# A change to a kernel

A Trainium2 kernel in Tile. Each change is traced through the code before it is run; then its result is given, and at the end why.

## The inputs

From the reference program:

~~~python
D_MODEL = 1024
BATCH = 1
SEQ = 256
DEPTH = 2
N_BRANCHES = 4
BRANCH_WIDTH = D_MODEL // N_BRANCHES
MOBA_HEADS = 4
MOBA_HEAD_DIM = BRANCH_WIDTH // MOBA_HEADS
MOBA_BLOCK = 256
MOBA_TOPK = 3
Q_BLOCK = 128
CONV_WIDTH = 3
POOL_WINDOWS = (2, 4, 8, 16)
POOL_GROUP = BRANCH_WIDTH // len(POOL_WINDOWS)
DIFF_HEADS = 4
DIFF_V_DIM = BRANCH_WIDTH // DIFF_HEADS
DIFF_QK_DIM = DIFF_V_DIM // 2
REL_BUCKETS = 32
REL_MAX_DIST = 128
N_ATTN_HEADS = MOBA_HEADS + DIFF_HEADS
N_MIX_SLICES = 10
W_IN_WIDTH = N_MIX_SLICES * BRANCH_WIDTH + N_BRANCHES * D_MODEL
D_FF_DENSE = 2816
N_EXPERTS = 8
TOP_K_EXPERTS = 2
D_FF_EXPERT = 3584
N_DENSE = (DEPTH + 1) // 2
N_MOE = DEPTH // 2
RMS_EPS = 1e-6
SUBLN_EPS = 1e-5
NEG_INF = -1e30
kernel_name = "hybrid_moba_conv_pool_diffattn_moe"
_drawn_inputs = setup_inputs
def setup_inputs(seed: int = 0) -> dict:
    key = jax.random.key(seed)
    ks = jax.random.split(key, 20)
    def nrm(k, shape, scale):
        return jax.random.normal(k, shape, jnp.float32) * scale
    return {
        "x": nrm(ks[0], (BATCH, SEQ, D_MODEL), 1.0),
        "bias_table": nrm(ks[1], (REL_BUCKETS, N_ATTN_HEADS), 0.5),
        "mix_norm_g": 1.0 + nrm(ks[2], (DEPTH, D_MODEL), 0.05),
        "w_in": nrm(ks[3], (DEPTH, D_MODEL, W_IN_WIDTH), D_MODEL ** -0.5),
        "conv_w": nrm(ks[4], (DEPTH, CONV_WIDTH, BRANCH_WIDTH), CONV_WIDTH ** -0.5),
        "pool_w": nrm(ks[5], (DEPTH, len(POOL_WINDOWS), POOL_GROUP, POOL_GROUP), POOL_GROUP ** -0.5),
        "pool_scale": 1.0 + nrm(ks[6], (DEPTH, BRANCH_WIDTH), 0.1),
        "diff_lambda": nrm(ks[7], (DEPTH, 4, DIFF_QK_DIM), 0.1),
        "diff_subln_g": 1.0 + nrm(ks[8], (DEPTH, DIFF_V_DIM), 0.05),
        "branch_proj": nrm(ks[9], (DEPTH, N_BRANCHES, BRANCH_WIDTH, D_MODEL), BRANCH_WIDTH ** -0.5),
        "w_out": nrm(ks[10], (DEPTH, D_MODEL, D_MODEL), D_MODEL ** -0.5),
        "ffn_norm_g": 1.0 + nrm(ks[11], (DEPTH, D_MODEL), 0.05),
        "dense_w1": nrm(ks[12], (N_DENSE, D_MODEL, D_FF_DENSE), D_MODEL ** -0.5),
        "dense_w3": nrm(ks[13], (N_DENSE, D_MODEL, D_FF_DENSE), D_MODEL ** -0.5),
        "dense_w2": nrm(ks[14], (N_DENSE, D_FF_DENSE, D_MODEL), D_FF_DENSE ** -0.5),
        "moe_router": nrm(ks[15], (N_MOE, D_MODEL, N_EXPERTS), D_MODEL ** -0.5),
        "moe_w1": nrm(ks[16], (N_MOE, N_EXPERTS, D_MODEL, D_FF_EXPERT), D_MODEL ** -0.5),
        "moe_w3": nrm(ks[17], (N_MOE, N_EXPERTS, D_MODEL, D_FF_EXPERT), D_MODEL ** -0.5),
        "moe_w2": nrm(ks[18], (N_MOE, N_EXPERTS, D_FF_EXPERT, D_MODEL), D_FF_EXPERT ** -0.5),
        "final_norm_g": 1.0 + nrm(ks[19], (D_MODEL,), 0.05),
    }
def setup_inputs(seed=0):
    import zlib
    import numpy as np
    out = dict(_drawn_inputs(seed))
    spreads = {}
    factors = {}
    for name, (base, spread) in spreads.items():
        noise = np.random.default_rng([zlib.crc32(name.encode()), seed]).standard_normal(out[name].shape)
        drawn = base * np.exp(spread * noise) if base else spread * noise
        out[name] = __import__('jax').numpy.asarray(drawn.astype(out[name].dtype))
    for name, factor in factors.items():
        out[name] = (out[name] * factor).astype(out[name].dtype)
    return out
~~~

## The kernel

This version passes the check below. Parts that the changes do not touch are left out, as marked.

~~~python
import math
from contextlib import ExitStack
import numpy as np
import concourse.bass as bass
import concourse.tile as tile
from concourse import mybir
F32 = mybir.dt.float32
F32R = mybir.dt.float32r
BF16 = mybir.dt.bfloat16
I32 = mybir.dt.int32
U32 = mybir.dt.uint32
AF = mybir.ActivationFunctionType
# ... lines 13 to 16 left out
P = 128
D = 1024
S = 256
KC = D // P
NT = S // P
# ... lines 22 to 24 left out
NE = 8
# ... lines 26 to 29 left out
NEG = -1e30
RMS_EPS = 1e-6
SUBLN_EPS = 1e-5
LAM_INIT = [0.8 - 0.6 * math.exp(-0.3 * i) for i in range(DEPTH)]
EXT = 384
# ... lines 35 to 41 stand in the diff
NMIX = M_CNT + 2 * S
def _consts():
    c = np.zeros((P, NCONST), np.float32)
    c[:, C_U:C_U + P] = np.triu(np.ones((P, P)), 1)
    c[:, C_IOTA:C_IOTA + P] = np.arange(1, P + 1)
# ... lines 47 to 56 left out
def _buckets():
# ... lines 58 to 61 left out
    b = np.where(n < ex, n, np.minimum(large, NBUCKET - 1))
    oh = np.zeros((NBUCKET + 1, EXT), np.float32)
    for m in range(EXT):
        dist = 255 - m
# ... lines 66 to 73 stand in the diff
        self.nsplit = 0
        self.ntake = 0
    def load(self, n=1):
        for _ in range(n):
# ... lines 78 to 110 stand in the diff
    def ahead(self, n, parts=1):
        while self.nsplit < min(self.ntake + n, len(self.specs)):
            self.split(parts)
    def take(self, look=2, parts=1):
        self.ahead(1 + look, parts)
        r = self.made[self.ntake]
        self.made[self.ntake] = None
        self.ntake += 1
        return r
def trunk(tc, x, bias_table, mix_norm_g, w_in, conv_w, pool_w, pool_scale, diff_lambda, diff_subln_g,
          branch_proj, w_out, ffn_norm_g, dense_w1, dense_w3, dense_w2, moe_router, moe_w1, moe_w3,
          moe_w2, final_norm_g, identity, consts, mconsts, onehot, out):
    nc = tc.nc
    ctx = ExitStack()
    with ctx:
        ctx.enter_context(tc.manual_schedule())
        cp = ctx.enter_context(tc.tile_pool(name="cp", bufs=1))
        prec = ctx.enter_context(ExitStack())
        pre = prec.enter_context(tc.tile_pool(name="pre", bufs=1, side="right"))
        dp = ctx.enter_context(tc.tile_pool(name="dp", bufs=1, space=DRAM))
        ps = ctx.enter_context(tc.tile_pool(name="ps", bufs=4, space=PSUM))
        rawp = ctx.enter_context(tc.tile_pool(name="rawp", bufs=RAW_BUFS))
        spl = ctx.enter_context(tc.tile_pool(name="spl", bufs=SPLIT_BUFS))
        np_ = ctx.enter_context(tc.tile_pool(name="np", bufs=2))
        hp = ctx.enter_context(tc.tile_pool(name="hp", bufs=1))
        sm = ctx.enter_context(tc.tile_pool(name="sm", bufs=4))
        def wk(name="wk"):
            return ps.tile([P, 512], F32, name=name, tag="wk")
        def acc(name="acc"):
            return ps.tile([P, 512], F32, name=name, tag="acc")
        mm = nc.tensor.matmul
        def mm3(o, lhs, rhs, first, last):
            mm(o, lhsT=lhs[0], rhs=rhs[0], start=first, stop=False)
            mm(o, lhsT=lhs[0], rhs=rhs[1], start=False, stop=False)
            mm(o, lhsT=lhs[1], rhs=rhs[0], start=False, stop=last)
        def copy_act(o, i):
            nc.scalar.copy(out=o, in_=i)
        xs = cp.tile([P, NT, D], F32, name="xs")
# ... lines 149 to 155 left out
        specs = []
        for l in range(DEPTH):
            specs += [win_spec(l, mix_cols[n]) for n in mix_names]
            for b in branch_order:
                gates = [win_spec(l, 10 * BW + b * D + j * 256) for j in range(4)]
                proj = [branch_proj[l, b].rearrange("(k p) n -> p k n", p=P)]
                specs += proj + gates if b == branch_order[-1] else gates + proj
            wo = w_out[l].rearrange("(k p) n -> p k n", p=P)
            specs += [wo[:, 4 * k:4 * k + 4, n * 512:(n + 1) * 512] for n in range(2) for k in range(2)]
            if l % 2 == 0:
                j = l // 2
                up = [[w[j].rearrange("(k p) n -> p k n", p=P)[:, :, u * 256:(u + 1) * 256] for u in range(FF // 256)]
                      for w in (dense_w1, dense_w3)]
                dn = [dense_w2[j, u * 256:(u + 1) * 256, :].rearrange("(k p) n -> p k n", p=P) for u in range(FF // 256)]
                for u in range(FF // 256 + 1):
                    if u < FF // 256:
# ... lines 172 to 178 stand in the diff
        onesb = cp.tile([P, P], BF16, name="onesb")
        nc.vector.memset(onesb, 1.0)
        warm = cp.tile([P, 8], F32, name="warm")
# ... lines 182 to 190 stand in the diff
        tab = pre.tile([NBUCKET + 1, 8], F32, name="tab")
        pw = pre.tile([P, DEPTH, 2, 64], F32, name="pw")
        dl = pre.tile([P, DEPTH, 4, 32], F32, name="dl")
        rt = cp.tile([P, KC, NE], F32, name="rt")
        def small_loads(oh):
# ... lines 196 to 203 left out
            nc.gpsimd.dma_start(out=dl.rearrange("p l m d -> p (l m d)"),
                                in_=diff_lambda.rearrange("l m d -> (l m d)").partition_broadcast(P))
# ... lines 206 to 211 left out
        upperb = cp.tile([P, P], BF16, name="upperb")
        upad = pre.tile([P, 2, 2 + S], F32, name="upad")
        nc.vector.memset(upad, 0.0)
        ppad = pre.tile([P, 2, 16 + S], F32, name="ppad")
        nc.vector.memset(ppad, 0.0)
        vecs = cp.tile([P, 50], F32, name="vecs")
        sg = cp.tile([P, DEPTH], F32, name="sg")
        neglam = cp.tile([P, DEPTH], F32, name="neglam")
        bias = pre.tile([P, 8, S], F32, name="bias")
        def new_ss():
            return sm.tile([P, 2], F32, name="ss", tag="ss")
        def split_pair(pool, shape, tag, bufs=None):
            return (pool.tile(shape, F32R, name=tag + "h", tag=tag + "h", bufs=bufs),
                    pool.tile(shape, F32R, name=tag + "l", tag=tag + "l", bufs=bufs))
        def keep_warm(n):
# ... lines 227 to 232 stand in the diff
                                 accum_out=ss[:, n:n + 1])
            if n == 0:
                nc.vector.tensor_scalar_add(ss[:, 0:1], ss[:, 0:1], D * RMS_EPS)
        def rstd(ss, r=None):
            v = sm.tile([P, 1], F32, name="v", tag="v")
            nc.vector.tensor_scalar(out=v, in0=ss[:, 1:2], scalar1=ss[:, 0:1], scalar2=1.0 / D, op0=ALU.add,
                                    op1=ALU.mult)
            if r is None:
                r = sm.tile([P, 1], F32, name="r", tag="r")
            nc.gpsimd.tensor_tensor(out=r, in0=v, in1=mhalf[:, 0:1], op=ALU.pow)
# ... lines 243 to 249 stand in the diff
            pt = wk("pt")
            for k in range(4):
                c = slice((4 * b + k) * P, (4 * b + k + 1) * P)
                mm(pt[:, k * P:(k + 1) * P], lhsT=xs[:, t, c], rhs=dg, start=True, stop=True)
            return pt
        def residual(t, n, pt):
            o = xs[:, t, n * 512:(n + 1) * 512]
            nc.vector.tensor_add(o, o, pt)
        class Norm:
            def __init__(self, row, tag):
                self.row = row
                self.hT = split_pair(hp, [P, KC, S], tag)
                self.ss = [new_ss() for _ in range(NT)]
                self.dg = [None] * NT
                self.h = {}
            def part(self, t, n):
                sumsq(t, n, self.ss[t])
                if n == 0:
                    return []
                self.dg[t] = norm_head(self.ss[t])[1]
                return [(5, lambda: self.high(t, 0)), (6, lambda: self.high(t, 1))]
            def part_of(self, t, b):
                return slice(None), slice(4 * b, 4 * b + 4), slice(t * P, (t + 1) * P)
            def high(self, t, b):
                pt = norm_rows(t, self.dg[t], b)
                g = vecs[:, self.row + 4 * b:self.row + 4 * b + 4].unsqueeze(2).to_broadcast([P, 4, P])
                h = pre.tile([P, 4, P], F32, name="h32", tag="h32", bufs=4)
                nc.vector.tensor_mul(h, pt.rearrange("p (k t) -> p k t", k=4), g)
                copy_act(self.hT[0][self.part_of(t, b)], h)
                self.h[t, b] = h
            def low(self, t, b):
                o = self.part_of(t, b)
                nc.vector.tensor_sub(self.hT[1][o], self.h.pop((t, b)), self.hT[0][o])
# ... lines 283 to 346 left out
        def mixer(l, mx, hT, mtag):
# ... lines 348 to 368 left out
            def scores(q, k, os_, kk, c, h):
                maps = len(os_)
                rs = sm.tile([P, 2, 2], F32, name="rs", tag="rs")
# ... lines 372 to 374 left out
                cols = ((0, P, P), (P, P + S, 0))
# ... lines 376 to 380 left out
                for m in range(maps):
                    lg = mx.tile([P, P + S], F32, name="lg", tag="lg", bufs=2)
                    for t, (c0, c1, b0) in enumerate(cols):
                        nc.vector.tensor_tensor_reduce(out=lg[:, c0:c1], in0=pts[m][:, c0:c1], in1=bias[:, h, b0:S],
                                                       scale=-1.0, scalar=3.0e38, op0=ALU.add, op1=ALU.min,
# ... lines 386 to 413 left out
            def a_V(h):
# ... lines 415 to 422 left out
                hi, lo = y[0]
# ... lines 424 to 460 left out
                    on = mx.tile([P, 512], F32, name="on", tag="s2")
# ... lines 462 to 466 left out
            def d_NT():
# ... lines 468 to 474 left out
                hi, lo = [z.rearrange("p c s -> p (c s)") for z in y[3]]
# ... lines 476 to 496 left out
            def pool_mm():
# ... lines 498 to 504 left out
                hi, lo = y[2]
                for c in range(2):
                    sc = vecs[:, 44 + 2 * l + c:45 + 2 * l + c]
# ... lines 508 to 520 left out
            def step():
# ... lines 522 to 549 left out
            for name in mix_names:
# ... lines 551 to 556 left out
                else:
# ... lines 558 to 572 left out
                    else:
                        u[name] = mx.tile([P, 2, S], F32, name=name, tag=name)
                        sc = {"qa": 64 ** -0.5, "qd": 32 ** -0.5}.get(name, 1.0)
# ... lines 576 to 630 left out
            def merged(j):
                dst, hi, lo = mg_at(mg, j), mg_at(mT[0], j), mg_at(mT[1], j)
# ... lines 633 to 676 left out
        def dense_ffn(fp, hT, nxt):
# ... lines 678 to 688 left out
            def down(i, w, t, n):
                c = slice(t * P, (t + 1) * P)
                f = slice(n * 512, (n + 1) * 512)
                gp = gT[i]
                for k in range(2):
                    mm3(ya[t][n], (gp[0][:, k, c], gp[1][:, k, c]), (w[0][:, k, f], w[1][:, k, f]),
                        i == 0 and k == 0, i == NU - 1 and k == 1)
            for i in range(NU):
# ... lines 697 to 708 left out
                if 0 < i < NU - 1:
                    w = st.take(0)
                    for t in range(NT):
                        for n in range(2):
                            down(i - 1, w, t, n)
                    st.ahead(3)
            wl = [st.take(0), st.take(0)]
            for n in range(2):
                for q in range(2):
                    down(NU - 2 + q, wl[q], 0, n)
                residual(0, n, ya[0][n])
                nxt.part(0, n)
            for q in range(2):
                down(NU - 2 + q, wl[q], 1, 0)
            residual(1, 0, ya[1][0])
            nxt.part(1, 0)
            down(NU - 2, wl[0], 1, 1)
            nxt.high(0, 0)
            nxt.high(0, 1)
            down(NU - 1, wl[1], 1, 1)
            nxt.close(1, 1, ya[1][1])
            nxt.last(st.ahead)
# ... lines 731 to 737 stand in the diff
                self.lp = sm.tile([P, NT, NE], F32, name="lp", tag="lp", **one)
                self.lg = sm.tile([P, NT, NE], F32, name="lgr", tag="lgr", **one)
                self.m8 = sm.tile([P, NT, 8], F32, name="m8", tag="m8", **one)
                self.i8 = sm.tile([P, NT, 8], U32, name="i8", tag="i8", **one)
                self.fi = sm.tile([P, NT, 2], F32, name="fi", tag="fi", **one)
                self.oh = [sm.tile([P, NT, NE], F32, name=f"oh{q}", tag=f"oh{q}", **one) for q in range(2)]
                self.mkb = sm.tile([P, NT, NE], BF16, name="mkb", tag="mkb", **one)
# ... lines 745 to 760 stand in the diff
                    c = slice((4 * n + k) * P, (4 * n + k + 1) * P)
                    nc.tensor.transpose(pt[:, k * P:(k + 1) * P], xs[:, t, c], ident)
                xT = self.mp.tile([P, 4, P], F32, name="xT", tag="g", bufs=2)
                for q in range(2):
                    copy_act(xT[:, 2 * q:2 * q + 2, :], pt[:, q * S:(q + 1) * S].rearrange("p (k t) -> p k t", k=2))
                self.xT = xT
            def logits(self, t, n):
                pl = wk("pl")
                for k in range(4):
                    mm(pl[:, 0:NE], lhsT=self.xT[:, k, :], rhs=rt[:, 4 * n + k, :], start=k == 0, stop=k == 3)
                if n == 0:
                    nc.vector.tensor_copy(out=self.lp[:, t, :], in_=pl[:, 0:NE])
                else:
                    nc.vector.tensor_add(self.lg[:, t, :], pl[:, 0:NE], self.lp[:, t, :])
# ... lines 775 to 782 left out
            def place(self, t):
                pp = wk("pp")
                for q in range(t):
                    mm(pp[:, 0:NE], lhsT=onesb, rhs=self.mkb[:, q, :], start=q == 0, stop=False)
                mm(pp[:, 0:NE], lhsT=upperb, rhs=self.mkb[:, t, :], start=t == 0, stop=True)
                return pp
            def placed(self, t, pp):
                nc.vector.scalar_tensor_tensor(out=self.po[:, t, :], in0=pp[:, 0:NE], scalar=1.0,
# ... lines 791 to 797 stand in the diff
                                                scalar1=float(base), scalar2=self.po[:, t, e:e + 1], op0=ALU.add,
                                                op1=ALU.is_equal)
                return self.sel
            def part(self, t, n):
                sumsq(t, n, self.ss[t])
                if n == 0:
                    return [(2, lambda: self.turn(t, 0)), (4, lambda: self.logits(t, 0))]
# ... lines 805 to 817 stand in the diff
                self.part(t, n)
            def last(self, ahead):
                t = NT - 1
# ... lines 821 to 836 stand in the diff
            select = route.select
            def s_(name, shape, dt=F32):
                return sm.tile(shape, dt, name=name, tag=name, bufs=1)
            gt = s_("gt", [P, NT, NE])
            ci = s_("ci", [P, 1], I32)
            def gates():
                de = s_("de", [P, NT, 1])
                nc.vector.tensor_sub(de, m8[:, :, 1:2], m8[:, :, 0:1])
                nc.vector.tensor_mul(de, de, route.r.unsqueeze(2))
# ... lines 846 to 852 left out
                for t in range(NT):
                    nc.vector.tensor_scalar_mul(gt[:, t, :], oh[0][:, t, :], w0[:, t, :])
                    nc.vector.scalar_tensor_tensor(out=gt[:, t, :], in0=oh[1][:, t, :], scalar=w1[:, t, :],
                                                   in1=gt[:, t, :], op0=ALU.mult, op1=ALU.add)
                pp = wk("pc")
                for t in range(NT):
                    mm(pp[:, 0:NE], lhsT=onesb, rhs=route.mkb[:, t, :], start=t == 0, stop=t == NT - 1)
                cf = s_("cf", [P, 1])
                nc.vector.tensor_reduce(out=cf, in_=pp[:, 0:NE], axis=AX.X, op=ALU.max)
                nc.vector.tensor_copy(out=ci, in_=cf)
# ... lines 863 to 888 stand in the diff
                c = slice(q * P, (q + 1) * P)
                for z in range(2):
                    w = mst.take()
                    for k in range(4):
                        kk = 4 * z + k
                        mm3(pt, (xg[z][:, 0, k, c], xg[z][:, 1, k, c]), (w[0][:, k, :], w[1][:, k, :]),
                            kk == 0, kk == KC - 1)
                return pt
            def swi(pa, pb):
                g = mp.tile([P, 512], F32, name="g", tag="g", bufs=2)
# ... lines 899 to 901 left out
            def g_T(g):
                pt = wk("gt")
                for q in range(4):
                    nc.tensor.transpose(pt[:, q * P:(q + 1) * P], g[:, q * P:(q + 1) * P], ident)
                gp = split_pair(mp, [P, 512], "gT", bufs=2)
                copy_act(gp[0], pt)
                nc.vector.tensor_sub(gp[1], pt, gp[0])
                return gp
            def down(yp, gp, i, w, z, ns=range(2)):
                for k in range(2):
                    q = 2 * z + k
                    c = slice(q * P, (q + 1) * P)
                    for n in ns:
                        f = slice(n * 512, (n + 1) * 512)
                        mm3(yp[n], (gp[0][:, c], gp[1][:, c]), (w[0][:, k, f], w[1][:, k, f]),
                            i == 0 and q == 0, i == NB - 1 and q == 3)
            def y_split(ys, yp, n):
                f = slice(n * 512, (n + 1) * 512)
                copy_act(ys[0][:, f], yp[n])
                nc.vector.tensor_sub(ys[1][:, f], yp[n], ys[0][:, f])
            def new_y():
                return split_pair(mp, [P, D], "ys", bufs=1)
            def scatter(e, ys, sT, n, then=None):
                f = slice(n * 512, (n + 1) * 512)
                for t in range(NT):
                    pt = wk("sc")
                    mm(pt, lhsT=sT[:, t, :], rhs=ys[0][:, f], start=True, stop=False)
                    mm(pt, lhsT=sT[:, t, :], rhs=ys[1][:, f], start=False, stop=True)
                    o = xs[:, t, f]
                    nc.vector.scalar_tensor_tensor(out=o, in0=pt, scalar=gt[:, t, e:e + 1], in1=o,
                                                   op0=ALU.mult, op1=ALU.add)
                    if then is not None:
# ... lines 934 to 940 stand in the diff
            pend = None
            for e in range(NE):
                for i in range(NB):
                    if i == 0:
                        yps[e] = [acc("y0"), acc("y1")]
                    pa = up(xg, e % 2)
                    if e == 0 and i == 0:
                        gates()
                    if prev is not None:
                        gp = g_T(prev[2])
                    pb = up(xg, e % 2)
                    g = swi(pa, pb)
                    if e % 2 == 0 and i == 1:
                        sT[e], sT[e + 1] = sel_T(sel, 0), sel_T(sel, 1)
                    if e % 2 == 1 and i == NB - 2 and e + 1 < NE:
                        sel = select((e + 1, e + 2), 0)
                    if e % 2 == 1 and i == NB - 1 and e + 1 < NE:
                        xg = gather(sel)
                    if pend is not None and i == 2:
# ... lines 960 to 971 stand in the diff
                            for n in range(2):
# ... lines 973 to 985 stand in the diff
                for b in range(2):
# ... lines 987 to 1003 stand in the diff
                            for k in range(4):
                                mm(pt, lhsT=xo[:, 4 * z + k, :], rhs=wv[:, k, :], start=z == 0 and k == 0,
                                   stop=z == 1 and k == 3)
                        ab.append(pt)
                    g = swi(*ab)
                    pt = wk("gt")
                    for q in range(4):
                        nc.tensor.transpose(pt[:, q * P:(q + 1) * P], g[:, q * P:(q + 1) * P], ident)
# ... lines 1012 to 1018 stand in the diff
                        for n in range(2):
                            f = slice(n * 512, (n + 1) * 512)
                            pt = wk("yo")
                            for k in range(2):
                                q = 2 * z + k
                                mm(pt, lhsT=go[:, q * P:(q + 1) * P], rhs=wv[:, k, f], start=k == 0, stop=k == 1)
# ... lines 1025 to 1028 left out
                for t in range(NT):
                    for n in range(2):
                        f = slice(n * 512, (n + 1) * 512)
                        pt = wk("sc")
                        mm(pt, lhsT=so[:, t * P:(t + 1) * P], rhs=yo[:, f], start=True, stop=True)
                        o = xs[:, t, f]
                        nc.vector.scalar_tensor_tensor(out=o, in0=pt, scalar=gt[:, t, e:e + 1], in1=o,
                                                       op0=ALU.mult, op1=ALU.add)
            top = nc.values_load(ci[0:1, 0:1], min_val=0, max_val=S)
# ... lines 1038 to 1055 stand in the diff
            here, there = tags[l % 2], tags[1 - l % 2]
            with tc.tile_pool(name=f"mx{l}", bufs=1) as mx:
                mT = mixer(l, mx, nxt.hT, there)
            j = l // 2
            if l % 2 == 0:
                with tc.tile_pool(name=f"fp{l}", bufs=1) as fp:
                    nxt = Norm(16 + 8 * l, here)
                    out_proj(mT, nxt, st, st.ahead)
                    hT = nxt.hT
                    nxt = Norm(8 * (l + 1), there)
                    dense_ffn(fp, hT, nxt)
            else:
# ... lines 1068 to 1075 stand in the diff
                    for n in range(len(work) + 1):
                        if n < len(work):
                            e, i = work[n]
                            for w_ in (moe_w1, moe_w3):
                                wv = w_[j, e].rearrange("(k p) n -> p k n", p=P)
                                msp += [wv[:, 4 * z:4 * z + 4, i * 512:(i + 1) * 512] for z in range(2)]
# ... lines 1082 to 1104 stand in the diff
def kernel(**inputs):
    import concourse.bacc as _bacc
    from concourse.bass_utils import run_bass_kernel_spmd as _run
    nc = _bacc.Bacc("TRN2", target_bir_lowering=False, num_devices=1)
    arrays, args = {}, []
    named = [(n, np.ascontiguousarray(inputs[n])) for n in _INS] + [("identity", np.eye(P, dtype=np.float32)), ("consts", _consts()), ("mconsts", _mixer_consts()), ("onehot", _buckets())]
    for name, a in named:
        arrays[f"in_{name}_dram"] = a
        args.append(nc.dram_tensor(f"in_{name}_dram", a.shape, mybir.dt.from_np(a.dtype), kind="ExternalInput").ap())
    args.append(nc.dram_tensor("out_0_dram", (1, S, D), F32, kind="ExternalOutput").ap())
# ... lines 1115 to 1118 left out
~~~

## The check

Each version is built for the chip and then run in the instruction-level simulator with its race detector on. The run must end, and the outputs must be finite and agree with the reference within bounds. A version can fail by a data race, a semaphore race, a deadlock, NaN or inf, wrong values, a read of memory that it has not written, or a refusal by the build. The simulator fills memory that was never written with NaN and refuses most reads of bytes that still belong to an earlier tile. Tile gives a tile its slot at its first write; tiles of one tag take their slots in the order in which the code first writes them, while other ready work may be reordered; a deadlock over slots is found when the kernel is built.

## Change 1, to the kernel above

~~~diff
--- before.py
+++ after.py
@@ -35,7 +35,8 @@
 WARM = 36
 RAW_BUFS = 3
 SPLIT_BUFS = 3
-RAW2_BUFS = 7
+RAW2_BUFS = 8
+FINE = 8
 C_U, C_IOTA, C_I8 = 0, 128, 256
 NCONST = 264
 M_J, M_CNT = 0, 128
@@ -66,8 +67,8 @@
         oh[b[dist] if dist >= 0 else NBUCKET, m] = 1.0
     return oh
 class Stream:
-    def __init__(self, nc, split_pool, specs, raws):
-        self.nc, self.sp, self.specs, self.raws = nc, split_pool, specs, raws
+    def __init__(self, nc, split_pool, specs, raws, fine=0):
+        self.nc, self.sp, self.specs, self.raws, self.fine = nc, split_pool, specs, raws, len(specs) - fine
         self.made = []
         self.open = None
         self.nraw = 0
@@ -78,33 +79,45 @@
             if self.nraw == len(self.specs):
                 return
             ap = self.specs[self.nraw]
-            pool = self.raws[self.nraw % len(self.raws)]
-            a, b = ap.shape[1], ap.shape[2]
-            t = pool.tile([P, 2048], F32, name="raw", tag="raw")
-            self.nc.sync.dma_start(out=t.rearrange("p (a b) -> p a b", a=a), in_=ap)
+            pool, tag = self.raws[self.nraw % len(self.raws)]
+            a = ap.shape[1]
+            t = pool.tile([P, 2048], F32, name="raw", tag=tag)
+            tv = t.rearrange("p (a b) -> p a b", a=a)
+            step = 1 if self.nraw >= self.fine else a
+            for q in range(0, a, step):
+                self.nc.sync.dma_start(out=tv[:, q:q + step, :], in_=ap[:, q:q + step, :])
             self.made.append((t, a))
             self.nraw += 1
-    def begin(self, parts=1):
-        if self.open is not None or self.nsplit == len(self.specs):
-            return
+    def start(self, parts):
         t, a = self.made[self.nsplit]
         hi = self.sp.tile([P, 2048], F32R, name="whi", tag="whi")
         lo = self.sp.tile([P, 2048], F32R, name="wlo", tag="wlo")
         n = 2048 // parts
-        cols = [slice(q * n, (q + 1) * n) for q in range(parts)]
-        for c in cols:
-            self.nc.scalar.copy(out=hi[:, c], in_=t[:, c])
-        self.open = t, a, hi, lo, cols
+        self.open = t, a, hi, lo, [slice(q * n, (q + 1) * n) for q in range(parts)]
+    def high(self, q):
+        t, a, hi, lo, cols = self.open
+        self.nc.scalar.copy(out=hi[:, cols[q]], in_=t[:, cols[q]])
+    def low(self, q):
+        t, a, hi, lo, cols = self.open
+        self.nc.vector.tensor_sub(lo[:, cols[q]], t[:, cols[q]], hi[:, cols[q]])
+    def done(self):
+        t, a, hi, lo, cols = self.open
+        self.open = None
+        self.made[self.nsplit] = (hi.rearrange("p (a b) -> p a b", a=a), lo.rearrange("p (a b) -> p a b", a=a))
+        self.nsplit += 1
+        self.load(self.nsplit + len(self.raws) - self.nraw)
+    def begin(self, parts=1):
+        if self.open is not None or self.nsplit == len(self.specs):
+            return
+        self.start(4 if self.nsplit >= self.fine else parts)
+        for q in range(len(self.open[4])):
+            self.high(q)
     def finish(self):
         if self.open is None:
             return
-        t, a, hi, lo, cols = self.open
-        self.open = None
-        for c in cols:
-            self.nc.vector.tensor_sub(lo[:, c], t[:, c], hi[:, c])
-        self.made[self.nsplit] = (hi.rearrange("p (a b) -> p a b", a=a), lo.rearrange("p (a b) -> p a b", a=a))
-        self.nsplit += 1
-        self.load(self.nsplit + len(self.raws) - self.nraw)
+        for q in range(len(self.open[4])):
+            self.low(q)
+        self.done()
     def split(self, parts=1):
         self.begin(parts)
         self.finish()
@@ -172,7 +185,7 @@
                         specs += [up[0][u], up[1][u]]
                     if u > 0:
                         specs.append(dn[u - 1])
-        st = Stream(nc, spl, specs, [rawp] * RAW_BUFS)
+        st = Stream(nc, spl, specs, [(rawp, "raw")] * RAW_BUFS)
         cst = cp.tile([P, NCONST], F32, name="cst")
         mhalf = cp.tile([P, 8], F32, name="mhalf")
         nc.vector.memset(mhalf, -0.5)
@@ -182,9 +195,10 @@
         nc.scalar.activation(out=warm, in_=mhalf, func=AF.Square)
         ident = cp.tile([P, P], F32, name="ident")
         nc.sync.dma_start(out=ident, in_=identity)
-        vrow = pre.tile([P, P], F32, name="vrow")
+        vrow = cp.tile([40, P], F32, name="vrow")
         nc.sync.dma_start(out=vrow[0:16, :], in_=mix_norm_g.rearrange("l (k p) -> (l k) p", p=P))
         nc.sync.dma_start(out=vrow[16:32, :], in_=ffn_norm_g.rearrange("l (k p) -> (l k) p", p=P))
+        nc.sync.dma_start(out=vrow[32:40, :], in_=final_norm_g.rearrange("(k p) -> k p", p=P))
         st.load(RAW_BUFS)
         vrow2 = pre.tile([18, P], F32, name="vrow2")
         cmx = pre.tile([P, NMIX], F32, name="cmx")
@@ -227,6 +241,10 @@
             pt = wk("kw")
             for _ in range(n):
                 mm(pt[:, 0:P], lhsT=onesb, rhs=onesb, start=True, stop=True)
+        def spread(row, pt):
+            for k in range(4):
+                mm(pt[:, k * P:(k + 1) * P], lhsT=ident[0:40, row + k:row + k + 1].to_broadcast([40, P]), rhs=vrow,
+                   start=True, stop=True)
         def sumsq(t, n, ss):
             junk = np_.tile([P, 512], BF16, name="junk", tag="junk", bufs=1)
             nc.scalar.activation(out=junk, in_=xs[:, t, n * 512:(n + 1) * 512], func=AF.Square,
@@ -243,7 +261,7 @@
             return r
         def norm_head(ss):
             r = rstd(ss)
-            dg = np_.tile([P, P], F32, name="dg", tag="dg")
+            dg = pre.tile([P, P], F32, name="dg", tag="dg", bufs=2)
             nc.vector.tensor_scalar_mul(dg, ident, r)
             return r, dg
         def norm_rows(t, dg, b):
@@ -731,7 +749,7 @@
         class Route:
             def __init__(self, l, mp, gb, tag):
                 self.mp, self.gb = mp, gb
-                self.hn = split_pair(hp, [P, NT, D], tag)
+                self.hn = hp.tile([P, NT, D], F32, name="hn", tag=tag + "h")
                 self.ss = [new_ss() for _ in range(NT)]
                 one = dict(bufs=1)
                 self.r = sm.tile([P, NT], F32, name="rr", tag="rr", **one)
@@ -745,16 +763,10 @@
                 self.po = sm.tile([P, NT, NE], F32, name="po", tag="po", **one)
                 self.sel = None
             def rows(self, t):
-                xn = self.mp.tile([P, D], F32, name="xn", tag=("ysh", "ysl")[t])
                 for n in range(2):
                     f = slice(n * 512, (n + 1) * 512)
-                    nc.vector.scalar_tensor_tensor(out=xn[:, f], in0=xs[:, t, f], scalar=self.r[:, t:t + 1],
-                                                   in1=self.gb[:, f], op0=ALU.mult, op1=ALU.mult)
-                    copy_act(self.hn[0][:, t, f], xn[:, f])
-                return xn
-            def rows_lo(self, t, xn, n):
-                f = slice(n * 512, (n + 1) * 512)
-                nc.vector.tensor_sub(self.hn[1][:, t, f], xn[:, f], self.hn[0][:, t, f])
+                    nc.vector.scalar_tensor_tensor(out=self.hn[:, t, f], in0=xs[:, t, f], scalar=self.r[:, t:t + 1],
+                                                   in1=self.gb[n], op0=ALU.mult, op1=ALU.mult)
             def turn(self, t, n):
                 pt = wk("xt")
                 for k in range(4):
@@ -791,7 +803,7 @@
                                                in1=self.mkb[:, t, :], op0=ALU.add, op1=ALU.mult)
             def select(self, es, base=0, ts=range(NT)):
                 if ts[0] == 0:
-                    self.sel = self.mp.tile([P, NT, 2, P], F32R, name="sel", tag="sel", bufs=1)
+                    self.sel = self.mp.tile([P, NT, 2, P], F32, name="sel", tag="sel", bufs=1)
                 for t in ts:
                     for q, e in enumerate(es):
                         nc.vector.tensor_scalar(out=self.sel[:, t, q, :], in0=cst[:, C_IOTA:C_IOTA + P],
@@ -805,13 +817,11 @@
                 rstd(self.ss[t], self.r[:, t:t + 1])
                 def settle():
                     self.choose(t)
-                    self.xn = self.rows(t)
+                    self.rows(t)
                 def position():
                     pp = self.place(t)
                     self.placed(t, pp)
                     self.select((0, 1), 0, range(t, t + 1))
-                    self.rows_lo(t, self.xn, 0)
-                    self.rows_lo(t, self.xn, 1)
                 return [(2, lambda: self.turn(t, 1)), (4, lambda: self.logits(t, 1)), (5, settle), (7, position)]
             def close(self, t, n, pt):
                 residual(t, n, pt)
@@ -821,16 +831,13 @@
                 keep_warm(WARM)
                 self.turn(t, 1)
                 keep_warm(12)
-                xn = self.rows(t)
+                self.rows(t)
                 self.logits(t, 1)
                 self.choose(t)
                 keep_warm(WARM)
                 pp = self.place(t)
-                self.rows_lo(t, xn, 0)
                 self.placed(t, pp)
                 self.select((0, 1), 0, range(t, t + 1))
-                keep_warm(20)
-                self.rows_lo(t, xn, 1)
         def moe(l, mp, xtag, mst, route):
             j = l // 2
             hn, m8, oh = route.hn, route.m8, route.oh
@@ -863,26 +870,23 @@
             def sel_T(sel, q):
                 pt = wk("st")
                 for t in range(NT):
-                    nc.tensor.transpose(pt[:, t * P:(t + 1) * P], sel[:, t, q, :].bitcast(F32), ident)
+                    nc.tensor.transpose(pt[:, t * P:(t + 1) * P], sel[:, t, q, :], ident)
                 sT = mp.tile([P, NT, P], F32R, name="sT", tag="sT", bufs=4)
                 copy_act(sT, pt[:, 0:S].rearrange("p (t s) -> p t s", t=2))
                 return sT
-            def gather(sel, act=False):
+            def gather(sel):
                 xg = [hp.tile([P, 2, 4, 2 * P], F32R, name="xg", tag=xtag + z) for z in "hl"]
-                for z in range(2):
-                    for b in range(4):
-                        pt = wk("ga")
-                        for c in range(2):
-                            k = 2 * b + c
-                            for t in range(NT):
-                                mm(pt[:, c * S:(c + 1) * S], lhsT=hn[z][:, t, k * P:(k + 1) * P],
-                                   rhs=sel[:, t, :, :], start=t == 0, stop=t == NT - 1)
-                        o = xg[b // 2][:, z, 2 * (b % 2):2 * (b % 2) + 2, :]
-                        i = pt.rearrange("p (c s) -> p c s", c=2)
-                        if act or (b + z) % 2 == 0:
-                            copy_act(o, i)
-                        else:
-                            nc.vector.tensor_copy(out=o, in_=i)
+                for b in range(4):
+                    pt = wk("ga")
+                    for c in range(2):
+                        k = 2 * b + c
+                        for t in range(NT):
+                            mm(pt[:, c * S:(c + 1) * S], lhsT=hn[:, t, k * P:(k + 1) * P],
+                               rhs=sel[:, t, :, :], start=t == 0, stop=t == NT - 1)
+                    hi, lo = [xg[b // 2][:, z, 2 * (b % 2):2 * (b % 2) + 2, :] for z in range(2)]
+                    i = pt.rearrange("p (c s) -> p c s", c=2)
+                    copy_act(hi, i)
+                    nc.vector.tensor_sub(lo, i, hi)
                 return xg
             def up(xg, q):
                 pt = wk("up")
@@ -934,7 +938,7 @@
                         then(t, n)
             sel = route.sel
             mst.ahead(2)
-            xg = gather(sel, True)
+            xg = gather(sel)
             sT = [None] * NE
             yps = [None] * NE
             prev = None
@@ -960,12 +964,15 @@
                         for n in range(2):
                             scatter(*pend, n)
                         pend = None
+                    if e == NE - 1 and i == 4:
+                        gb = [acc("gb"), acc("gb")]
+                        for n in range(2):
+                            spread(32 + 4 * n, gb[n])
                     if prev is not None:
                         end = e == NE - 1 and i == NB - 1
                         for z in range(2):
                             down(yps[prev[0]], gp, prev[1], mst.take((1 - z) if end else 2), z)
                             if end and z == 0:
-                                mst.ahead(2)
                                 ge = g_T(g)
                         if prev[1] == NB - 1:
                             ys = new_y()
@@ -973,13 +980,13 @@
                                 y_split(ys, yps[prev[0]], n)
                             pend = (prev[0], ys, sT[prev[0]])
                     prev = (e, i, g)
-            w = [mst.take(0), mst.take(0, 2)]
+            w = mst.take(0)
             def overflow(e):
                 sel = select((e,), P)
                 pt = wk("st")
                 for t in range(NT):
-                    nc.tensor.transpose(pt[:, t * P:(t + 1) * P], sel[:, t, 0, :].bitcast(F32), ident)
-                so = mp.tile([P, S], F32, name="so", tag="so")
+                    nc.tensor.transpose(pt[:, t * P:(t + 1) * P], sel[:, t, 0, :], ident)
+                so = np_.tile([P, S], F32, name="so", tag="junk", bufs=1)
                 nc.vector.tensor_copy(out=so, in_=pt[:, 0:S])
                 yo = mp.tile([P, D], F32, name="yo", tag="ysh")
                 xo = mp.tile([P, KC, P], F32, name="xo", tag="ysl")
@@ -987,17 +994,16 @@
                     pt = wk("go")
                     for c in range(4):
                         k = 4 * b + c
-                        for z in range(2):
-                            for t in range(NT):
-                                mm(pt[:, c * P:(c + 1) * P], lhsT=hn[z][:, t, k * P:(k + 1) * P], rhs=sel[:, t, 0, :],
-                                   start=z == 0 and t == 0, stop=z == 1 and t == NT - 1)
+                        for t in range(NT):
+                            mm(pt[:, c * P:(c + 1) * P], lhsT=hn[:, t, k * P:(k + 1) * P], rhs=sel[:, t, 0, :],
+                               start=t == 0, stop=t == NT - 1)
                     nc.vector.tensor_copy(out=xo[:, 4 * b:4 * b + 4, :], in_=pt.rearrange("p (c s) -> p c s", c=4))
                 for i in range(NB):
                     ab = []
                     for w_ in (moe_w1, moe_w3):
                         pt = wk("uo")
                         for z in range(2):
-                            t_ = rawp.tile([P, 2048], F32, name="raw", tag="raw")
+                            t_ = mst.raws[0][0].tile([P, 2048], F32, name="raw", tag="raw")
                             wv = t_.rearrange("p (a b) -> p a b", a=4)
                             nc.sync.dma_start(out=wv, in_=w_[j, e].rearrange("(k p) n -> p k n", p=P)
                                               [:, 4 * z:4 * z + 4, i * 512:(i + 1) * 512])
@@ -1012,7 +1018,7 @@
                     go = mp.tile([P, 512], F32, name="go", tag="g", bufs=2)
                     nc.vector.tensor_copy(out=go, in_=pt)
                     for z in range(2):
-                        t_ = rawp.tile([P, 2048], F32, name="raw", tag="raw")
+                        t_ = mst.raws[0][0].tile([P, 2048], F32, name="raw", tag="raw")
                         wv = t_.rearrange("p (a b) -> p a b", a=2)
                         r0 = i * 512 + z * 256
                         nc.sync.dma_start(out=wv, in_=moe_w2[j, e, r0:r0 + 256, :].rearrange("(k p) n -> p k n", p=P))
@@ -1038,18 +1044,55 @@
             with tc.If(top > P):
                 for e in range(NE):
                     overflow(e)
-            e, ys = NE - 1, new_y()
+            e = NE - 1
             ss = [new_ss() for _ in range(NT)]
-            def part(t, n):
-                sumsq(t, n, ss[t])
-            for z in range(2):
+            yp = yps[e]
+            ys = new_y()
+            xt = hp.tile([P, NT, D], F32, name="xt", tag=xtag + "h")
+            def last_down(n, w, q):
+                c = slice(q * P, (q + 1) * P)
+                mm3(yp[n], (ge[0][:, c], ge[1][:, c]), (w[0][:, q, :], w[1][:, q, :]), q == 0 and NB == 1, q == 3)
+            for q in range(4):
+                last_down(0, w, q)
+            mst.start(4)
+            wn = [z.rearrange("p (a b) -> p a b", a=4) for z in mst.open[2:4]]
+            for q in range(2):
+                mst.high(q)
+                mst.low(q)
+                last_down(1, wn, q)
+            y_split(ys, yp, 0)
+            for q in range(2, 4):
+                mst.high(q)
+                mst.low(q)
+            scatter(e, ys, sT[e], 0)
+            for q in range(2, 4):
+                last_down(1, wn, q)
+            y1 = mp.tile([P, 512], F32, name="y1", tag="g", bufs=2)
+            sumsq(0, 0, ss[0])
+            copy_act(y1, yp[1])
+            sumsq(1, 0, ss[1])
+            for t in range(NT):
+                nc.vector.tensor_mul(xt[:, t, 0:512], xs[:, t, 0:512], gb[0])
+            sc = []
+            for t in range(NT):
+                pt = wk("sc")
+                mm(pt, lhsT=sT[e][:, t, :].bitcast(F32), rhs=y1, start=True, stop=True)
+                sc.append(pt)
+            rs = []
+            for t in range(NT):
+                o = xs[:, t, 512:1024]
+                nc.vector.scalar_tensor_tensor(out=o, in0=sc[t], scalar=gt[:, t, e:e + 1], in1=o,
+                                               op0=ALU.mult, op1=ALU.add)
+                sumsq(t, 1, ss[t])
+            for t in range(NT):
+                rs.append(rstd(ss[t]))
+            for t in range(NT):
+                nc.scalar.activation(out=xt[:, t, 0:512], in_=xt[:, t, 0:512], func=AF.Copy, scale=rs[t])
+                nc.vector.scalar_tensor_tensor(out=xt[:, t, 512:1024], in0=xs[:, t, 512:1024], scalar=rs[t],
+                                               in1=gb[1], op0=ALU.mult, op1=ALU.mult)
                 for n in range(2):
-                    down(yps[e], ge, NB - 1, w[z], z, range(n, n + 1))
-                    if z == 1:
-                        y_split(ys, yps[e], n)
-            scatter(e, ys, sT[e], 0, part)
-            scatter(e, ys, sT[e], 1, part)
-            return ss
+                    f = slice(n * 512, (n + 1) * 512)
+                    (nc.scalar, nc.sync)[n].dma_start(out=out[0, t * P:(t + 1) * P, f], in_=xt[:, t, f])
         hk = [None]
         tags = ("hA", "hB")
         for l in range(DEPTH):
@@ -1068,8 +1111,12 @@
                 prec.close()
                 with (tc.tile_pool(name="raw2", bufs=RAW2_BUFS, reuse_waits="tile") as raw2,
                       tc.tile_pool(name="mp", bufs=1) as mp):
-                    gb = mp.tile([P, D], F32, name="gb", tag="gb")
-                    nc.gpsimd.dma_start(out=gb, in_=ffn_norm_g[l].partition_broadcast(P))
+                    gb = []
+                    for n in range(2):
+                        pt = wk("gb")
+                        spread(16 + 8 * l + 4 * n, pt)
+                        gb.append(mp.tile([P, 512], F32, name="gb", tag=("gTh", "gTl")[n], bufs=2))
+                        copy_act(gb[n], pt)
                     msp = []
                     NB = FE // 512
                     work = [(e, i) for e in range(NE) for i in range(NB)]
@@ -1082,23 +1129,15 @@
                         if n > 0:
                             e, i = work[n - 1]
                             wv = moe_w2[j, e, i * 512:(i + 1) * 512, :].rearrange("(k p) n -> p k n", p=P)
-                            msp += [wv[:, 2 * z:2 * z + 2, :] for z in range(2)]
-                    mst = Stream(nc, spl, msp, [raw2] * RAW2_BUFS + [rawp] * RAW_BUFS)
+                            if n == len(work):
+                                msp += [wv[:, :, z * 512:(z + 1) * 512] for z in range(2)]
+                            else:
+                                msp += [wv[:, 2 * z:2 * z + 2, :] for z in range(2)]
+                    mst = Stream(nc, spl, msp, [(raw2, "raw")] * RAW2_BUFS + [(hp, here + "l")] + [(rawp, "raw")] * RAW_BUFS, FINE)
                     mst.load(len(mst.raws))
                     route = Route(l, mp, gb, here)
                     out_proj(mT, route, mst, mst.ahead)
-                    gb = mp.tile([P, D], F32, name="gb", tag="gb")
-                    nc.gpsimd.dma_start(out=gb, in_=final_norm_g.partition_broadcast(P))
-                    ss = moe(l, mp, there, mst, route)
-                    rs = [rstd(s) for s in ss]
-                    xt = hp.tile([P, NT, D], F32, name="xt", tag=here + "h")
-                    for t in range(NT):
-                        xn = xt[:, t, :]
-                        for n in range(2):
-                            f = slice(n * 512, (n + 1) * 512)
-                            nc.vector.scalar_tensor_tensor(out=xn[:, f], in0=xs[:, t, f], scalar=rs[t],
-                                                           in1=gb[:, f], op0=ALU.mult, op1=ALU.mult)
-                            (nc.sync, nc.scalar)[n].dma_start(out=out[0, t * P:(t + 1) * P, f], in_=xn[:, f])
+                    moe(l, mp, there, mst, route)
 _INS = ["x", "bias_table", "mix_norm_g", "w_in", "conv_w", "pool_w", "pool_scale", "diff_lambda", "diff_subln_g",
         "branch_proj", "w_out", "ffn_norm_g", "dense_w1", "dense_w3", "dense_w2", "moe_router", "moe_w1", "moe_w3",
         "moe_w2", "final_norm_g"]
~~~

### Trace

1. Hunks in order.
 - `RAW2_BUFS` goes from 7 to 8; `FINE = 8` is new.
 - `Stream` takes (pool, tag) pairs, loads its last `fine` specs by several DMAs, and is divided into `start/high/low/done`.
 - `st` is adapted to the pairs. `vrow` becomes [40, P] in `cp`, with `final_norm_g` in rows 32 to 39.
 - `spread` is new: K=40 matmuls with a broadcast column of `ident`.
 - `dg` moves from `np_` to `pre`.
 - `Route.hn` becomes one F32 tile (tag hBh); `xn` and `rows_lo` go; `sel` is F32.
 - `gather` runs once in F32 and splits after PSUM. `gb` sits in two `acc` banks from e=7, i=4.
 - `overflow` takes raw tiles from `mst.raws[0][0]`, and `so` takes tag `junk`.
 - The tail of `moe` is rewritten and writes `out` itself.
 - The main loop builds `gb` in tags gTh/gTl, slices the last `dn` by columns, and adds (hp, hBl) as a raw slot.

2. Tags of layer 1. Layer 0 makes `Norm(8 * (l + 1), there)` with there = hB, so layer 1 reads hT in hB, and `mixer(..., there)` gets hA for mT. Is hBl free for raw data? Its last tile is hT[1], read by the mixer. `mst.load` is emitted after `mT = mixer(...)`, and the new `hn` uses only hBh. The shapes agree: 2048 F32 and [8, 256] are both 8 KiB. The DMA waits for the mixer's reads. No further `hA`/`hB` "l" user remains except `xg` in hAl. Closed.

3. Raw rotation. `len(raws)` is 8+1+3 = 12. Specs 0..7 go to raw2, 8 to hBl, 9..11 to rawp; spec 12 reuses raw2 slot 0. `done` calls `self.load(self.nsplit + len(self.raws) - self.nraw)`, so spec n+12 is loaded after split n is emitted. In each pool the oldest tile is the one just split: spec 20 goes to hBl after split 8, spec 21 to rawp after split 9. No slot cycle arises.

4. Fine loads. The spec count is 56*6 = 336, so `self.fine` is 328. Spec 328 and later issue `a` DMAs over `tv[:, q:q+1, :]`; a=4 gives four of 512 columns, a=2 two of 1024. All 2048 columns are written in either case. `begin` gives four pieces of 512, so each piece lies inside one DMA's columns. The DMAs have disjoint destinations, so their lack of mutual order (the Trainium skill's DMA page orders none of them) is harmless; the readers wait on the completions.

5. Take count at the end. Item 0 takes 4, items 1..55 take 6 each: 334. In the last trip the up of spec 331 with look=2 splits through 333; `take(1)` and `take(0)` return 332 and 333. `w = mst.take(0)` splits 334, in the slot freed by 331. `mst.start(4)` opens 335, in the slot of 332, whose `down` is already emitted. `made[335]` exists: it was loaded when nsplit reached 324. Closed.

6. Does `overflow` overwrite spec 335's raw tile? 335 mod 12 = 11, a rawp slot, not yet split. The overflow tiles now come from raw2, whose last specs 324..331 are split. Disjoint.

7. `spread`. out[m, n] = sum over p of ident[p, row+k]*vrow[p, n] = vrow[row+k, n]. For the route, 16+8*1+4n gives rows 24..31, which is ffn layer 1; for the final norm, rows 32..39. All 40 rows are written by the three DMAs. Four `start=True` matmuls share a bank; the PSUM page says only bits are cleared, and nothing accumulates later. Both operands are F32 from partition 0. Hidden readers of `vrow` are left out; printed rows 0..31 keep their contents.

8. `gb` in `acc`. Four banks: yps[6], yps[7], then gb. yps[6] is evacuated by `y_split` at e=7, i=0; yps[7] is first written at i=1, gb at i=4. First-write order matches code order. gb lives to the end and no later `acc` follows. The route `gb` holds one of two slots in gTh and gTl; `g_T` reaches that slot again after `rows` has read it.

9. `gather`. lhsT `hn` and rhs `sel` are both F32. Each group ends (t=1) before the second half of the bank begins. `copy_act(hi, i)` then `tensor_sub(lo, i, hi)`: the subtraction waits on hi, so ACT and DVE do not read the bank together. hi/lo fall at `xg[b // 2][:, z, 2*(b%2)...]`, the layout `up` reads. F32 `sel` transposes against F32 `ident`.

10. Tail accumulation. `last_down` has start False, because NB = 7, and continues yp begun at i=0; stop at q=3. Spec 334 is `wv[:, :, 0:512]`, so `w[0][:, q, :]` pairs rows q*128 with `ge[:, c]`. `wn` is the same for columns 512..1023, and its q=0..3 follow high/low 0..3. `ys` halves 0:512 only are written, and only `scatter(..., 0)` reads them.

11. Could PE, ACT and DVE wait in a ring? PE: down0 q0..3, down1 q0,q1, scatter, down1 q2,q3. ACT: high0, high1, y copy, high2, high3. The y copy waits only for down0, scatter only for y_split, down1 q2 only for high2/low2. No ring.

12. `y1` (tag g) follows the g of (7,6), read by `ge`; it takes the older slot. lhsT is bitcast to F32 beside F32 `y1`. `xt` takes hAh after the last `up`. ACT Copy with `scale=rs[t]` is a per-partition pointer, which the ScalarE page allows. Every VectorE operation has one PSUM tensor: `gb[n]` or `sc[t]`, never both. Each half is written before its output DMA; four DMAs cover t×n.

13. `dg` in `pre`: printed users of `norm_head` are `Norm.part`, which like `h32` in `pre` ends before `prec.close()`. Route uses only `rstd`. Outside MoE: pre +512, cp +512, np −1024: even.

14. Space in MoE, bytes per partition. cp about 11392; rawp 24576; spl 49152; hp 32768; junk 1024; raw2 65536; mp: g 4096, gT 8192, sT 4096, ys 8192, sel 2048 = 26624. Sum 211072. With sm of about 1500 it is near 212600, under about 208 KiB. Some `sm` tags and hidden tiles are left out, so the margin is not provable. `so` and old `gb` left mp (5 KiB), dg left np; growth is about 2.5 KiB.

15. Weighing. No printed line shows a stale read, ring or illegal operand. The riskiest new access is the raw DMA into hBl, closed by its emission after the mixer and by `hn` no longer using that tag. The thin space total is the remaining risk. The forecast is a pass, with a build refusal for space as the main alternative.

Verdict before the run: it passes the check (chance of passing: 77 in 100).

### Result

The version passed the check.

## Why change 1 passed

A near version deadlocked:

~~~text
DeadlockException: Deadlock detected!
Tile raw_13990 (needed by I-13958, BassTileConditionalBlock from kernel.py::1043) is waiting for a slot of tag 'raw' (without tag= or offset=, a tile's tag is its name) of pool 'rawp' (bufs=3); only 1 of that tag's slots is held (by raw_13696), but this control-flow block can't start until as many are free as its body uses.
If the tiles on a line above must be live at the same time, raise bufs= for their tag or give some of them another tag.
  line 1151, in kernel: with tile.TileContext(nc) as tc:
~~~

From that version to this one (the hunks that bear on the fault; 5 others are left out):

~~~diff
--- before.py
+++ after.py
@@ -1003,5 +1004,5 @@
                         pt = wk("uo")
                         for z in range(2):
-                            t_ = rawp.tile([P, 2048], F32, name="raw", tag="raw")
+                            t_ = mst.raws[0][0].tile([P, 2048], F32, name="raw", tag="raw")
                             wv = t_.rearrange("p (a b) -> p a b", a=4)
                             nc.sync.dma_start(out=wv, in_=w_[j, e].rearrange("(k p) n -> p k n", p=P)
@@ -1018,5 +1019,5 @@
                     nc.vector.tensor_copy(out=go, in_=pt)
                     for z in range(2):
-                        t_ = rawp.tile([P, 2048], F32, name="raw", tag="raw")
+                        t_ = mst.raws[0][0].tile([P, 2048], F32, name="raw", tag="raw")
                         wv = t_.rearrange("p (a b) -> p a b", a=2)
                         r0 = i * 512 + z * 256
~~~

The easiest place to break is the `tc.If(top > P)` block. `w = mst.take(0)` splits spec 334, but spec 335 stays loaded and unsplit until `mst.start(4)` after the block. With 12 raw slots (8 raw2, 1 hp, 3 rawp), 335 mod 12 = 11, a rawp slot.

The near version's overflow body took its tiles from `rawp`. The message reports that one rawp slot was held, by raw_13696, likely spec 335. It also states the deciding rule: a control-flow block "can't start until as many are free as its body uses". The holder is read only after the block, so neither could proceed.

Here both overflow loads use `mst.raws[0][0].tile(...)`, which is raw2. Its last eight tiles, specs 324 to 331, are all split before the block, so all its slots can become free. Spec 335 can stay in rawp.

The original kernel also used `rawp` in `overflow`. There spec 335 sat in raw2 (10 raw slots, 335 mod 10 = 5), not in rawp, and both last specs were split before the block: spec 334 by `mst.ahead(2)` in the last trip, spec 335 by `mst.take(0, 2)`. The five other hunks between the near version and this one are not printed.

On a chip. No chip run of this version is shown, and a pass in the simulator leaves that open.

The trace in hindsight. The forecast was right. Step 6 decided it: spec 335 in rawp, overflow in raw2, with correct indices. It asked only about overwriting and missed the rule on free slots at block entry.

Step 11's "scatter waits only for y_split" is false: its matmul also needs a `wk` bank and `sT[e]`. Its "The y copy waits only for down0" is false too: the copy is the first write of `ys`, whose slots (bufs=1) were last used in code order by `yo` and `xo` in `overflow`.

Step 12's "follows the g of (7,6)" is false: in code order the last earlier tile of tag g is `go` in `overflow`. Its "`gb[n]` or `sc[t]`" for every VectorE operation omits `yp[n]` in `y_split` and `pt` in `scatter`, and `mst.low` reads no PSUM tensor at all.

Step 14's sum recounts to 211072 bytes against about 208 KiB. The pass settles its space doubt for the build. Steps 7 and 14 leaned on left-out lines.

To carry over. When a change leaves a prefetched tile unread across a `tc.If` block, check that each tag of which the block uses only tiles first written in it can have as many slots free at block entry as its body uses, up to all of them, even if the branch is rarely taken.
